# Two transformer blocks with attention, convolution, pooling and gated feed-forward layers

A Trainium2 kernel in Tile, and a series of changes to it. Each change is traced through the code, then its result is given.

The kernel runs two transformer blocks on 256 tokens, multiplying by weight tiles of up to 512 × 512 that are streamed from DRAM. Each weight tile is fetched on the sync queue into a `raw` slot and split in two units by ScalarE and VectorE into a high part `wh` and a remainder `wl`; three float32r products per block then accumulate in a PSUM `acc` tile. The main loop issues, per unit, the split of a unit `SPLIT_AHEAD` further on, on odd units a fetch `AHEAD` tiles further on, and then the matmuls. Side work such as transposes, attention heads and pooling sits in a heap; `now` gains one per `kk` pass and `run_due` runs at most two due tasks after a pass. The kernel enters `tc.manual_schedule()`, so engines follow the written order and wait on one another through data and slots.

## The inputs

The reference program's inputs, by name, type and shape:

~~~text
x: float32 [1, 256, 2048]
g_mix: float32 [1, 2048]
w_in: float32 [1, 2048, 10248]
b_f: float32 [1, 8]
b_gate: float32 [1, 4096]
conv_w: float32 [1, 3, 1024]
w_conv_out: float32 [1, 1024, 2048]
w_attn_out: float32 [1, 1024, 2048]
w_mix_out: float32 [1, 2048, 2048]
g_mlp: float32 [1, 2048]
w_ff1: float32 [1, 2048, 8192]
w_ff2: float32 [1, 8192, 2048]
g_final: float32 [2048]
attn_norm_g_2: float32 [1, 2048]
w_in_2: float32 [1, 2048, 4096]
q_norm_g_2: float32 [1, 128]
k_norm_g_2: float32 [1, 128]
rel_bias_2: float32 [8, 32]
pool_w_2: float32 [1, 4, 256, 256]
pool_scale_2: float32 [1, 1024]
w_out_2: float32 [1, 2048, 2048]
ffn_norm_g_2: float32 [1, 2048]
w_up_2: float32 [1, 2048, 11264]
conv_w_2: float32 [1, 3, 11264]
conv_b_2: float32 [1, 11264]
w_down_2: float32 [1, 5632, 2048]
~~~

## The kernel

This version passes the check below.

~~~python
import heapq
import math
from contextlib import ExitStack
import numpy as np
import concourse.bass as bass
import concourse.tile as tile
from concourse import mybir
from concourse._compat import with_exitstack
F32 = mybir.dt.float32
F32R = mybir.dt.float32r
AF = mybir.ActivationFunctionType
OP = mybir.AluOpType
AX = mybir.AxisListType
PSUM = bass.MemoryType.PSUM
DRAM = bass.MemoryType.DRAM
P = 128
T = 256
TB = T // P
D = 2048
NH = 8
W1 = 1024
FF1 = 8192
FF2 = 5632
EPS = 1e-6
NEG = -1e30
CW = 512
MAXCOL = 384
C_IDENT, C_TRI, C_MASK, C_OH, C_MG = 0, 128, 256, 384, 768
C_ALL = C_MG + 4 * 384
def shape_constants():
    c = np.zeros((P, C_ALL), np.float32)
    i = np.arange(P)
    c[:, C_IDENT:C_IDENT + P] = np.eye(P)
    c[:, C_TRI:C_TRI + P] = i[:, None] <= i[None, :]
    c[:, C_MASK:C_MASK + P] = np.where(i[None, :] <= i[:, None], 0.0, NEG)
    n = np.maximum(np.arange(T), 16).astype(np.float32)
    steps = np.log(n / np.float32(16)) / np.float32(math.log(64)) * np.float32(16)
    bucket = np.where(np.arange(T) < 16, np.arange(T), np.minimum(16 + steps.astype(np.int32), 31))
    for m in range(383):
        dist = 255 - m
        if dist >= 0:
            c[bucket[dist], C_OH + m] = 1.0
        else:
            c[32, C_OH + m] = NEG
    s, t = np.arange(T)[:, None], np.arange(T)[None, :]
    for g, w in enumerate((2, 4, 8, 16)):
        mean = np.where((s <= t) & (s > t - w), 1.0 / np.minimum(t + 1, w), 0.0) - (s == t)
        c[:, C_MG + g * 384:C_MG + g * 384 + 256] = mean[:P]
        c[:, C_MG + g * 384 + 256:C_MG + (g + 1) * 384] = mean[P:, P:]
    return c
@with_exitstack
def tile_two_blocks(
    ctx: ExitStack, tc: tile.TileContext,
    x, g_mix, w_in, b_f, b_gate, conv_w, w_conv_out, w_attn_out, w_mix_out, g_mlp, w_ff1, w_ff2,
    g_final, attn_norm_g_2, w_in_2, q_norm_g_2, k_norm_g_2, rel_bias_2, pool_w_2, pool_scale_2,
    w_out_2, ffn_norm_g_2, w_up_2, conv_w_2, conv_b_2, w_down_2, cst, out,
):
    nc = tc.nc
    V, S, TE = nc.vector, nc.scalar, nc.tensor
    def pool(name, bufs, space=None):
        kw = {"space": space} if space else {}
        return ctx.enter_context(tc.tile_pool(name=name, bufs=bufs, **kw))
    const = pool("const", 1)
    raw_p = pool("raw", 4)
    wh_p = pool("wh", 3)
    wl_p = pool("wl", 3)
    k_p = pool("kk", 11)
    z_p = pool("z", 4)
    s_p = pool("s", 2)
    pt_p = pool("pt", 3)
    bg_p = pool("bg", 2)
    st_p = pool("st", 4)
    dr_p = pool("dr", 1, DRAM)
    acc_p = pool("acc", 2, PSUM)
    tr_p = pool("tr", 4, PSUM)
    ctx.enter_context(tc.manual_schedule())
    tasks, seq, now, ready = [], [0], [0], set()
    def later(delay, fn, *keys):
        seq[0] += 1
        heapq.heappush(tasks, (now[0] + delay, seq[0], fn, keys))
    def run_one():
        _, _, fn, keys = heapq.heappop(tasks)
        fn()
        ready.update(keys)
    def run_due(most=2):
        while tasks and most and tasks[0][0] <= now[0]:
            run_one()
            most -= 1
    def need(key):
        while key not in ready:
            run_one()
    xs = [const.tile([P, TB, CW], F32, name=f"x{n}") for n in range(4)]
    xr = x[0].rearrange("(b p) d -> p b d", p=P)
    cc = const.tile([P, 384], F32, name="cc")
    gm_rows = const.tile([16, P], F32, name="gm_rows")
    nc.scalar.dma_start(cc, cst[:, 0:384])
    nc.sync.dma_start(xs[0], xr[:, :, 0:CW])
    nc.scalar.dma_start(gm_rows, g_mix[0].rearrange("(b c) -> b c", c=P))
    ident = cc[:, C_IDENT:C_IDENT + P]
    tri = cc[:, C_TRI:C_TRI + P]
    mask = cc[:, C_MASK:C_MASK + P]
    chunks, before = [], {}
    def add_chunk(w, row0s, c0, ncol, acts, evac):
        chunks.append((w, row0s, c0, ncol, acts, evac))
    K = {}
    def kt_tile(key):
        K[key] = k_p.tile([P, 2, 4, T], F32R, tag="k", name="k_" + key.replace(" ", "_"))
        return K[key]
    def split_out(key, j, n, p, scales=None):
        if key not in K:
            kt_tile(key)
        k = K[key]
        if scales is None:
            S.copy(k[:, 0, j:j + n, :], p)
            V.tensor_tensor(out=k[:, 1, j:j + n, :], in0=p, in1=k[:, 0, j:j + n, :].bitcast(F32), op=OP.subtract)
            return
        for i in range(n):
            S.activation(k[:, 0, j + i, :], p[:, i, :], AF.Copy, scale=scales[i])
            V.scalar_tensor_tensor(out=k[:, 1, j + i, :], in0=p[:, i, :], scalar=scales[i],
                                   in1=k[:, 0, j + i, :].bitcast(F32), op0=OP.mult, op1=OP.subtract)
    def transposed(z, use, delay, keys=(), gap=1):
        def task(b):
            p = tr_p.tile([P, 2, T], F32, tag="tr", name="p_t")
            for j in range(2):
                for tb in range(TB):
                    TE.transpose(p[:, j, tb * P:(tb + 1) * P], z[:, tb, (2 * b + j) * P:(2 * b + j + 1) * P], ident)
            use(b, p)
        for b in range(2):
            mine = [k for i, k in enumerate(keys) if i // 2 == b]
            later(delay + gap * b, lambda b=b: task(b), *mine)
    def group_keys(key):
        return [f"{key} {j}" for j in range(4)]
    ehalf = const.tile([P, 8], F32, name="ehalf")
    V.memset(ehalf, -0.5)
    def rstd(y, total, width, n):
        v = st_p.tile([P, 8], F32, tag="sv", name="sv")[:, :n]
        t = st_p.tile([P, 8], F32, tag="stt", name="stt")[:, :n]
        V.tensor_scalar(v, total, 1.0 / width, EPS, op0=OP.mult, op1=OP.add)
        nc.gpsimd.tensor_tensor(out=y, in0=v, in1=ehalf[:, :n], op=OP.pow)
        V.tensor_tensor(out=t, in0=y, in1=y, op=OP.mult)
        V.tensor_tensor(out=t, in0=t, in1=v, op=OP.mult)
        V.tensor_scalar(t, t, -0.5, 1.5, op0=OP.mult, op1=OP.add)
        V.tensor_tensor(out=y, in0=y, in1=t, op=OP.mult)
    def squares(part, n):
        for tb in range(TB):
            junk = s_p.tile([P, CW], F32, tag="junk", name="junk", bufs=1)
            S.activation(junk, xs[n][:, tb, :], AF.Square, accum_out=part[:, tb, n:n + 1])
    def rstd_of(part, name):
        tot = st_p.tile([P, 2], F32, tag="tot", name="tot")
        V.tensor_reduce(tot, part, AX.X, OP.add)
        y = const.tile([P, 2], F32, name=name)
        rstd(y, tot, D, 2)
        return y
    def part_tile(name):
        return const.tile([P, TB, 4], F32, name=name)
    R = {}
    def to_acts(name, n, gcol, delay):
        key = f"{name}{n}"
        def use(b, p):
            split_out(key, 2 * b, 2, p, [gcol[:, 4 * n + 2 * b + i:4 * n + 2 * b + i + 1] for i in range(2)])
        transposed(xs[n], use, delay, group_keys(key))
    gm = const.tile([P, 16], F32, name="gm")
    def gm_cols():
        p = tr_p.tile([P, 2, T], F32, tag="tr", name="p_t")
        TE.transpose(p[:, 0, 0:16], gm_rows, ident[0:16, 0:16])
        V.tensor_copy(gm, p[:, 0, 0:16])
    vcol = const.tile([P, 10, 16], F32, name="vcol")
    VEC = {"g_mlp": 0, "g_final": 1, "attn_g": 2, "ffn_g": 3, "cw0": 4, "cw1": 5, "cw2": 6, "ps": 7, "qn": 8, "kn": 9}
    def col(name, i):
        return vcol[:, VEC[name], i:i + 1]
    ccol = const.tile([P, 4, 88], F32, name="ccol")
    gfa = const.tile([P, 16], F32, name="gfa")
    bfb = const.tile([P, NH], F32, name="bfb")
    def load_vectors():
        rows = k_p.tile([16, 10, P], F32, tag="k", name="vrows")
        V.memset(rows, 0.0)
        for name, ap in (("g_mlp", g_mlp), ("g_final", g_final), ("attn_g", attn_norm_g_2), ("ffn_g", ffn_norm_g_2)):
            ap = ap if name == "g_final" else ap[0]
            nc.gpsimd.dma_start(rows[:, VEC[name], :], ap.rearrange("(b c) -> b c", c=P))
        nc.gpsimd.dma_start(rows[0:8, 4:7, :], conv_w[0].rearrange("j (b c) -> b j c", c=P))
        nc.gpsimd.dma_start(rows[0:8, 7, :], pool_scale_2[0].rearrange("(b c) -> b c", c=P))
        nc.gpsimd.dma_start(rows[0:1, 8, :], q_norm_g_2)
        nc.gpsimd.dma_start(rows[0:1, 9, :], k_norm_g_2)
        nc.gpsimd.dma_start(bfb, bass.AP(tensor=b_f.tensor, offset=b_f.offset, ap=[[0, P], [1, NH]]))
        def task():
            p = tr_p.tile([P, 512], F32, tag="tr", name="p_v")
            for i in range(10):
                TE.transpose(p[:, i * 16:(i + 1) * 16], rows[:, i, :], ident[0:16, 0:16])
            V.tensor_copy(vcol, p[:, 0:160].rearrange("p (a b) -> p a b", b=16))
            V.tensor_scalar(vcol[:, VEC["qn"], 0:1], vcol[:, VEC["qn"], 0:1], P ** -0.5, None, op0=OP.mult)
            V.tensor_tensor(out=gfa, in0=vcol[:, VEC["g_final"], :], in1=vcol[:, VEC["attn_g"], :], op=OP.mult)
        later(8, task, "vcol")
    def load_conv_vectors():
        rows = z_p.tile([88, 4, P], F32, tag="z", name="crows")
        nc.gpsimd.dma_start(rows[:, 0:3, :], conv_w_2[0].rearrange("j (b c) -> b j c", c=P))
        nc.gpsimd.dma_start(rows[:, 3, :], conv_b_2[0].rearrange("(b c) -> b c", c=P))
        def task():
            p = tr_p.tile([P, 512], F32, tag="tr", name="p_v")
            for i in range(4):
                TE.transpose(p[:, i * 88:(i + 1) * 88], rows[:, i, :], ident[0:88, 0:88])
            V.tensor_copy(ccol, p[:, 0:352].rearrange("p (a b) -> p a b", b=88))
        later(8, task, "ccol")
    AT = {}
    def head_scores(blk, h, key):
        half, hh = divmod(h, 4)
        qk = AT[blk, "qk", half]
        nb = AT[blk, "nb", half]
        s = s_p.tile([P, CW], F32, tag="s", name="s_att")[:, 0:MAXCOL]
        p = tr_p.tile([P, 512], F32, tag="tr", name="p_s")
        TE.matmul(p[:, 0:P], qk[:, 0, hh, 0:P], qk[:, 1, hh, 0:P], start=True, stop=True)
        TE.matmul(p[:, P:3 * P], qk[:, 0, hh, P:T], qk[:, 1, hh, :], start=True, stop=True)
        if blk == 1:
            c = AT["c"]
            V.scalar_tensor_tensor(out=s[:, 0:P], in0=p[:, 0:P], scalar=c[:, 0, h:h + 1], in1=nb[:, hh, 0:P],
                                   op0=OP.add, op1=OP.add)
            V.scalar_tensor_tensor(out=s[:, P:], in0=p[:, P:MAXCOL], scalar=c[:, 1, h:h + 1], in1=nb[:, hh, P:],
                                   op0=OP.add, op1=OP.add)
        else:
            V.tensor_tensor(out=s, in0=p[:, 0:MAXCOL], in1=nb[:, hh, :], op=OP.add)
        st = st_p.tile([P, 6], F32, tag="sm", name="sm")
        cols = (slice(0, P), slice(P, MAXCOL))
        for i in range(2):
            V.tensor_reduce(st[:, i:i + 1], s[:, cols[i]], AX.X, OP.max, negate=True)
        for i in range(2):
            S.activation(s[:, cols[i]], s[:, cols[i]], AF.Exp, bias=st[:, i:i + 1], accum_out=st[:, 2 + i:3 + i])
        V.reciprocal(st[:, 4:6], st[:, 2:4])
        for i in range(2):
            V.tensor_scalar(s[:, cols[i]], s[:, cols[i]], st[:, 4 + i:5 + i], None, op0=OP.mult)
        def turn():
            p = tr_p.tile([P, 512], F32, tag="tr", name="p_p")
            for i in range(3):
                TE.transpose(p[:, i * P:(i + 1) * P], s[:, i * P:(i + 1) * P], ident)
            pt = pt_p.tile([P, MAXCOL], F32, tag="pt", name="pt")
            S.copy(pt, p[:, 0:MAXCOL])
            AT[blk, "pt", h] = pt
        later(4, turn, key)
    def head_values(blk, h):
        need(f"{blk}pt{h}")
        half, hh = divmod(h, 4)
        v, pt = AT[blk, "v"], AT[blk, "pt", h]
        p = tr_p.tile([P, 2, T], F32, tag="tr", name="p_t")
        TE.matmul(p[:, 0, :], v[:, 0, h * P:(h + 1) * P], pt[:, 0:T], start=True, stop=False)
        TE.matmul(p[:, 0, P:T], v[:, 1, h * P:(h + 1) * P], pt[:, T:MAXCOL], start=False, stop=True)
        split_out(f"{blk}a{half}", hh, 1, p[:, 0:1, :])
    def head_task(blk, h, delay):
        later(delay, lambda: head_scores(blk, h, f"{blk}pt{h}"))
    def qk_use(blk, half, which, scale=None):
        def use(b, p):
            if (blk, "qk", half) not in AT:
                AT[blk, "qk", half] = k_p.tile([P, 2, 4, T], F32, tag="k", name="k_qk")
            o = AT[blk, "qk", half][:, which, 2 * b:2 * b + 2, :]
            if scale is None:
                S.copy(o, p)
            else:
                S.activation(o, p, AF.Copy, scale=scale)
        return use
    hT = lambda name: [f"{name}{n}" for n in range(4)]
    part0 = part_tile("part0")
    lf = const.tile([P, TB, NH], F32, name="lf")
    def evac_v(i):
        def evac(acc):
            if i == 0:
                AT[1, "v"] = k_p.tile([P, TB, W1], F32, tag="k", name="k_v")
            v = AT[1, "v"]
            c0, c1 = i * 344, min(i * 344 + 344, W1)
            for tb in range(TB):
                S.activation(v[:, tb, c0:c1], acc[:, tb, 0:c1 - c0], AF.Copy, scale=R["r1"][:, tb:tb + 1])
            if i == 2:
                forget(acc[:, :, 336:344])
        return evac
    def forget(lg):
        a = st_p.tile([P, TB, NH], F32, tag="lfa", name="lfa")
        for tb in range(TB):
            V.scalar_tensor_tensor(out=lf[:, tb, :], in0=lg[:, tb, :], scalar=R["r1"][:, tb:tb + 1], in1=bfb,
                                   op0=OP.mult, op1=OP.add)
        m = st_p.tile([P, TB, NH], F32, tag="lfm", name="lfm")
        V.tensor_scalar(m, lf, 0.0, None, op0=OP.min)
        V.scalar_tensor_tensor(out=a, in0=m, scalar=2.0, in1=lf, op0=OP.mult, op1=OP.subtract)
        S.activation(a, a, AF.Exp)
        S.activation(a, a, AF.Ln, bias=1.0)
        V.tensor_tensor(out=lf, in0=m, in1=a, op=OP.subtract)
        later(3, cumulated)
    def cumulated():
        p = tr_p.tile([P, 512], F32, tag="tr", name="p_c")
        ones = const.tile([P, P], F32, name="ones")
        V.memset(ones, 1.0)
        TE.matmul(p[:, 0:8], tri, lf[:, 0, :], start=True, stop=True)
        TE.matmul(p[:, 8:16], ones, lf[:, 0, :], start=True, stop=False)
        TE.matmul(p[:, 8:16], tri, lf[:, 1, :], start=False, stop=True)
        c = const.tile([P, TB, NH], F32, name="c")
        V.tensor_copy(c, p[:, 0:16].rearrange("p (a b) -> p a b", b=NH))
        AT["c"] = c
        q = tr_p.tile([P, 512], F32, tag="tr", name="p_c")
        TE.matmul(q[0:8, 0:P], lf[:, 0, :], tri, start=True, stop=True)
        TE.matmul(q[0:8, P:T], lf[:, 0, :], ones, start=True, stop=False)
        TE.matmul(q[0:8, P:T], lf[:, 1, :], tri, start=False, stop=True)
        cn = s_p.tile([NH, T], F32, tag="s", name="cn")
        S.mul(cn, q[0:8, 0:T], -1.0)
        cd = dr_p.tile([NH, T], F32, name="cd")
        nc.gpsimd.dma_start(cd, cn)
        for half in range(2):
            nb = k_p.tile([P, 4, MAXCOL], F32, tag="k", name="k_nb")
            o = cd.offset + half * 4 * T
            nc.gpsimd.dma_start(nb[:, :, 0:P], bass.AP(tensor=cd.tensor, offset=o, ap=[[0, P], [T, 4], [1, P]]))
            nc.gpsimd.dma_start(nb[:, :, P:MAXCOL], bass.AP(tensor=cd.tensor, offset=o, ap=[[0, P], [T, 4], [1, T]]))
            for c0 in (0, T):
                V.tensor_tensor(out=nb[:, :, c0:c0 + P], in0=nb[:, :, c0:c0 + P],
                                in1=mask[:, None, :].to_broadcast([P, 4, P]), op=OP.add)
            AT[1, "nb", half] = nb
    def evac_scaled(rname, then, mult=None):
        def evac(acc):
            z = z_p.tile([P, TB, CW], F32, tag="z", name="z")
            for tb in range(TB):
                S.activation(z[:, tb, :], acc[:, tb, :], AF.Copy, scale=R[rname][:, tb:tb + 1])
            then(z)
        return evac
    def q1_done(half):
        def then(z):
            transposed(z, qk_use(1, half, 0), 2)
        return then
    def k1_done(half):
        def then(z):
            transposed(z, qk_use(1, half, 1), 2)
            for i in range(4):
                h = 4 * half + i
                head_task(1, h, 5 + 7 * i)
                later(5 + 7 * i + 6, lambda h=h: head_values(1, h), f"1a{half} {i}")
        return then
    CV = {}
    def evac_u(half):
        def evac(acc):
            z = CV["cc", half]
            for tb in range(TB):
                V.scalar_tensor_tensor(out=z[:, tb, :], in0=acc[:, tb, :], scalar=R["r1"][:, tb:tb + 1],
                                       in1=z[:, tb, :], op0=OP.mult, op1=OP.mult)
            cv = z_p.tile([P, 4, T], F32, tag="z", name="z_cv")
            CV["y", half] = cv
            def use(b, p):
                for j in range(2):
                    i = 2 * b + j
                    ch = half * 4 + i
                    conv3(cv[:, i, :], p[:, j, :], [col(f"cw{t}", ch) for t in range(3)], 0.0)
            transposed(z, use, 2)
        return evac
    def conv3(o, u, w, bias):
        S.activation(o, u, AF.Identity, bias=bias, scale=w[2])
        V.scalar_tensor_tensor(out=o[:, 1:T], in0=u[:, 0:T - 1], scalar=w[1], in1=o[:, 1:T], op0=OP.mult, op1=OP.add)
        V.scalar_tensor_tensor(out=o[:, 2:T], in0=u[:, 0:T - 2], scalar=w[0], in1=o[:, 2:T], op0=OP.mult, op1=OP.add)
    def split_sb(key, j, n, a):
        if key not in K:
            kt_tile(key)
        k = K[key]
        S.copy(k[:, 0, j:j + n, :], a)
        V.tensor_tensor(out=k[:, 1, j:j + n, :], in0=a, in1=k[:, 0, j:j + n, :].bitcast(F32), op=OP.subtract)
    def cb_done(half):
        def then(z):
            cv = CV["y", half]
            def use(b, p):
                a = cv[:, 2 * b:2 * b + 2, :]
                V.tensor_tensor(out=a, in0=a, in1=p, op=OP.mult)
                split_sb(f"cy{half}", 2 * b, 2, a)
            transposed(z, use, 2, group_keys(f"cy{half}"))
        return then
    GT = {}
    def bcast_row(ap1d, c0, n):
        t = bg_p.tile([P, CW], F32, tag="bg", name="bg")
        nc.gpsimd.dma_start(t[:, 0:n], bass.AP(tensor=ap1d.tensor, offset=ap1d.offset + c0, ap=[[0, P], [1, n]]))
        return t
    def evac_gate(which, n):
        def evac(acc):
            z = z_p.tile([P, TB, CW], F32, tag="z", name="z_g")
            b = GT.pop(("b", which, n))
            for tb in range(TB):
                V.scalar_tensor_tensor(out=z[:, tb, :], in0=acc[:, tb, :], scalar=R["r1"][:, tb:tb + 1], in1=b,
                                       op0=OP.mult, op1=OP.add)
            S.activation(z, z, AF.Sigmoid)
            GT[which, n] = z
        return evac
    def evac_co(n):
        def evac(acc):
            z = GT["c", n]
            V.tensor_tensor(out=z, in0=z, in1=acc, op=OP.mult)
        return evac
    def evac_ao(n):
        def evac(acc):
            z, za = GT.pop(("c", n)), GT.pop(("a", n))
            V.tensor_tensor(out=za, in0=za, in1=acc, op=OP.mult)
            V.tensor_tensor(out=z, in0=z, in1=za, op=OP.add)
            transposed(z, lambda b, p: split_out(f"mg{n}", 2 * b, 2, p), 2, group_keys(f"mg{n}"))
        return evac
    def evac_add(n, then=None):
        def evac(acc):
            V.tensor_tensor(out=xs[n], in0=xs[n], in1=acc, op=OP.add)
            if then:
                then(n)
        return evac
    def next_acts(name, gfn, part, rname):
        def then(n):
            if n == 0:
                need("vcol")
            to_acts(name, n, gfn(), 2)
            squares(part, n)
            if n == 3:
                R[rname] = rstd_of(part, rname)
        return then
    def evac_ff(key):
        def evac(acc):
            z = z_p.tile([P, TB, CW], F32, tag="z", name="z_f")
            for tb in range(TB):
                S.activation(z[:, tb, :], acc[:, tb, :], AF.Relu, scale=R["r2"][:, tb:tb + 1])
            V.tensor_tensor(out=z, in0=z, in1=z, op=OP.mult)
            transposed(z, lambda b, p: split_out(key, 2 * b, 2, p), 2, group_keys(key))
        return evac
    part2, part3 = part_tile("part2"), part_tile("part3")
    def close_block(n):
        to_acts("i", n, gfa, 2)
        squares(part2, n)
        if n == 3:
            R["rf"] = rstd_of(part2, "rf")
            for m in range(4):
                later(5 + m, lambda m=m: final_norm(m))
    def final_norm(m):
        b = bcast_row(g_final, m * CW, CW)
        for tb in range(TB):
            V.scalar_tensor_tensor(out=xs[m][:, tb, :], in0=xs[m][:, tb, :], scalar=R["rf"][:, tb:tb + 1], in1=b,
                                   op0=OP.mult, op1=OP.mult)
        squares(part3, m)
        if m == 3:
            y = rstd_of(part3, "r3")
            V.tensor_tensor(out=y, in0=y, in1=R["rf"], op=OP.mult)
            R["r3"] = y
            ready.add("r3")
    def headnorm(z):
        sq = z_p.tile([P, TB, CW], F32, tag="z", name="z_sq")
        V.tensor_tensor(out=sq, in0=z, in1=z, op=OP.mult)
        tot = st_p.tile([P, 8], F32, tag="hn", name="hn")
        y = st_p.tile([P, 8], F32, tag="hy", name="hy")
        V.tensor_reduce(tot, sq.rearrange("p b (h d) -> p (b h) d", d=P), AX.X, OP.add)
        rstd(y, tot, P, 8)
        zz = z.rearrange("p b (h d) -> p (b h) d", d=P)
        V.tensor_tensor(out=zz, in0=zz, in1=y[:, :, None].to_broadcast([P, 8, P]), op=OP.mult)
    def q2_done(half):
        def then(z):
            headnorm(z)
            transposed(z, qk_use(2, half, 0, col("qn", 0)), 4)
        return then
    def k2_done(half):
        def then(z):
            headnorm(z)
            transposed(z, qk_use(2, half, 1, col("kn", 0)), 4)
            if half == 0:
                rel_bias_tiles()
            for i in range(4):
                h = 4 * half + i
                head_task(2, h, 7 + 7 * i)
                later(7 + 7 * i + 6, lambda h=h: head_values(2, h), f"2a{half} {i}")
        return then
    def rel_bias_rows():
        oh = s_p.tile([33, 384], F32, tag="s", name="oh")
        nc.gpsimd.dma_start(oh, cst[0:33, C_OH:C_OH + 384])
        rb = const.tile([33, NH], F32, name="rb")
        V.memset(rb[32:33, :], 1.0)
        nc.gpsimd.dma_start(rb[0:32, :], rel_bias_2.rearrange("h b -> b h"))
        def task():
            p = tr_p.tile([P, 512], F32, tag="tr", name="p_b")
            TE.matmul(p[0:8, 0:384], rb, oh, start=True, stop=True)
            e = s_p.tile([NH, 384], F32, tag="s", name="e")
            V.tensor_copy(e, p[0:8, 0:384])
            ed = dr_p.tile([NH, P * CW], F32, name="ed")
            nc.gpsimd.dma_start(bass.AP(tensor=ed.tensor, offset=ed.offset, ap=[[P * CW, NH], [CW + 1, P], [1, 383]]),
                                e[:, None, 0:383].to_broadcast([NH, P, 383]))
            AT["ed"] = ed
        later(8, task, "ed")
    def rel_bias_tiles():
        ed = AT["ed"]
        for half in range(2):
            nb = k_p.tile([P, 4, MAXCOL], F32, tag="k", name="k_nb")
            o = ed.offset + half * 4 * P * CW + 127
            for c0, o, n in ((0, o + P, P), (P, o, T)):
                nc.gpsimd.dma_start(nb[:, :, c0:c0 + n],
                                    bass.AP(tensor=ed.tensor, offset=o, ap=[[CW, P], [P * CW, 4], [1, n]]))
            AT[2, "nb", half] = nb
    def v2_done(half):
        def evac(acc):
            need("r3")
            if half == 0:
                AT[2, "v"] = k_p.tile([P, TB, W1], F32, tag="k", name="k_v")
            v = AT[2, "v"]
            for tb in range(TB):
                S.activation(v[:, tb, half * CW:(half + 1) * CW], acc[:, tb, :], AF.Copy, scale=R["r3"][:, tb:tb + 1])
        return evac
    PW = {}
    def load_pool(half):
        raw = raw_p.tile([P, 2, 2, T], F32, tag="raw", name="raw_pw")
        nc.sync.dma_start(raw, pool_w_2[0, 2 * half:2 * half + 2].rearrange("g (k p) c -> p g k c", p=P))
        mg = z_p.tile([P, 2, 384], F32, tag="z", name="mg")
        c0 = C_MG + 2 * half * 384
        nc.gpsimd.dma_start(mg, cst[:, c0:c0 + 768].rearrange("p (g c) -> p g c", c=384))
        PW["mg"], PW["raw"] = mg, raw
    def p2_done(half):
        def then(z):
            mg, raw = PW["mg"], PW["raw"]
            def mix(gg):
                p = tr_p.tile([P, 2, T], F32, tag="tr", name="p_t")
                for j in range(2):
                    c0 = (2 * gg + j) * P
                    TE.matmul(p[:, j, :], z[:, 0, c0:c0 + P], mg[:, gg, 0:T], start=True, stop=False)
                    TE.matmul(p[:, j, P:T], z[:, 1, c0:c0 + P], mg[:, gg, T:MAXCOL], start=False, stop=True)
                split_out(f"m{half}", 2 * gg, 2, p)
            def project():
                pw = k_p.tile([P, 2, 2, 2, T], F32R, tag="k", name="k_pw")
                wh, wl = pw[:, 0], pw[:, 1]
                S.copy(wh, raw)
                V.tensor_tensor(out=wl, in0=raw, in1=wh.bitcast(F32), op=OP.subtract)
                k = K[f"m{half}"]
                for gg in range(2):
                    p = tr_p.tile([P, 2, T], F32, tag="tr", name="p_t")
                    for co in range(2):
                        n = 0
                        for kt in range(2):
                            for a, b in ((wh, 0), (wh, 1), (wl, 0)):
                                TE.matmul(p[:, co, :], a[:, gg, kt, co * P:(co + 1) * P], k[:, b, 2 * gg + kt, :],
                                          start=(n == 0), stop=(n == 5))
                                n += 1
                    g = 2 * half + gg
                    split_out(f"m{half}", 2 * gg, 2, p, [col("ps", 2 * g + i) for i in range(2)])
            for gg in range(2):
                later(2 + gg, lambda gg=gg: mix(gg))
            later(5, project, *group_keys(f"m{half}"))
        return then
    FU = {}
    def evac_up(which, j, key):
        def then(z):
            cv = z_p.tile([P, 4, T], F32, tag="z", name="z_cv")
            def use(b, p):
                a = cv[:, 2 * b:2 * b + 2, :]
                for i in range(2):
                    ch = (0 if which == "g" else 44) + 4 * j + 2 * b + i
                    conv3(a[:, i, :], p[:, i, :], [ccol[:, t, ch:ch + 1] for t in range(3)], ccol[:, 3, ch:ch + 1])
                if which == "g":
                    sg = s_p.tile([P, 2, T], F32, tag="s", name="sg")
                    S.activation(sg, a, AF.Sigmoid)
                    V.tensor_tensor(out=a, in0=a, in1=sg, op=OP.mult)
                else:
                    g = FU["g", j][:, 2 * b:2 * b + 2, :]
                    V.tensor_tensor(out=a, in0=a, in1=g, op=OP.mult)
                    split_sb(key, 2 * b, 2, a)
            if which == "g":
                FU["g", j] = cv
            transposed(z, use, 2, group_keys(key) if which == "v" else (), gap=2)
        return then
    G4 = [0, 512, 1024, 1536]
    wi = w_in[0]
    for i in range(3):
        add_chunk(wi, G4, 5120 + i * 344, 344, hT("h"), evac_v(i))
    for half in range(2):
        add_chunk(wi, G4, 3072 + half * CW, CW, hT("h"), evac_scaled("r1q", q1_done(half)))
        add_chunk(wi, G4, 4096 + half * CW, CW, hT("h"), evac_scaled("r1", k1_done(half)))
    for half in range(2):
        def keep_cc(z, half=half):
            CV["cc", half] = z
        add_chunk(wi, G4, 1024 + half * CW, CW, hT("h"), evac_scaled("r1", keep_cc))
        add_chunk(wi, G4, 2048 + half * CW, CW, hT("h"), evac_u(half))
        add_chunk(wi, G4, half * CW, CW, hT("h"), evac_scaled("r1", cb_done(half)))
    def load_bias(which, n):
        GT["b", which, n] = bcast_row(b_gate[0], (0 if which == "c" else D) + n * CW, CW)
    for n in range(4):
        before[len(chunks)] = lambda n=n: load_bias("c", n)
        add_chunk(wi, G4, 6152 + n * CW, CW, hT("h"), evac_gate("c", n))
        before[len(chunks)] = lambda n=n: load_bias("a", n)
        add_chunk(wi, G4, 8200 + n * CW, CW, hT("h"), evac_gate("a", n))
        add_chunk(w_conv_out[0], G4[:2], n * CW, CW, ["cy0", "cy1"], evac_co(n))
        add_chunk(w_attn_out[0], G4[:2], n * CW, CW, ["1a0", "1a1"], evac_ao(n))
    part1 = part_tile("part1")
    before[len(chunks)] = load_conv_vectors
    for n in range(4):
        add_chunk(w_mix_out[0], G4, n * CW, CW, hT("mg"),
                  evac_add(n, next_acts("f", lambda: vcol[:, VEC["g_mlp"], :], part1, "r2")))
    for blk in range(4):
        for i in range(4):
            j = 4 * blk + i
            add_chunk(w_ff1[0], G4, j * CW, CW, hT("f"), evac_ff(f"u{j}"))
        for n in range(4):
            add_chunk(w_ff2[0], [(4 * blk + i) * CW for i in range(4)], n * CW, CW, [f"u{4 * blk + i}" for i in range(4)],
                      evac_add(n, close_block if blk == 3 else None))
    wi2 = w_in_2[0]
    for half in range(2):
        if half == 0:
            before[len(chunks) + 1] = lambda: (need("r3"), need("ed"))
        add_chunk(wi2, G4, 2 * W1 + half * CW, CW, hT("i"), v2_done(half))
    for half in range(2):
        add_chunk(wi2, G4, half * CW, CW, hT("i"), evac_scaled("r3", q2_done(half)))
        add_chunk(wi2, G4, W1 + half * CW, CW, hT("i"), evac_scaled("r3", k2_done(half)))
    for half in range(2):
        before[len(chunks)] = lambda half=half: load_pool(half)
        add_chunk(wi2, G4, 3 * W1 + half * CW, CW, hT("i"), evac_scaled("r3", p2_done(half)))
    part4 = part_tile("part4")
    for n in range(4):
        add_chunk(w_out_2[0], [1024, 1536, 0, 512], n * CW, CW, ["m0", "m1", "2a0", "2a1"],
                  evac_add(n, next_acts("g", lambda: vcol[:, VEC["ffn_g"], :], part4, "r4")))
    outr = out[0].rearrange("(b p) d -> p b d", p=P)
    def store(n):
        nc.sync.dma_start(outr[:, :, n * CW:(n + 1) * CW], xs[n])
    j = 0
    for cnt in (4, 4, 3):
        js = list(range(j, j + cnt))
        j += cnt
        for jj in js:
            add_chunk(w_up_2[0], G4, jj * CW, CW, hT("g"), evac_scaled("r4", evac_up("g", jj, f"d{jj}")))
            add_chunk(w_up_2[0], G4, FF2 + jj * CW, CW, hT("g"), evac_scaled("r4", evac_up("v", jj, f"d{jj}")))
        for n in range(4):
            add_chunk(w_down_2[0], [jj * CW for jj in js], n * CW, CW, [f"d{jj}" for jj in js],
                      evac_add(n, store if j == 11 else None))
    wtiles = []
    for ci, (w, rows, c0, ncol, acts, evac) in enumerate(chunks):
        for gi, r0 in enumerate(rows):
            wtiles.append((ci, w, r0, c0, ncol, acts[gi], gi == 0, gi == len(rows) - 1, evac))
    units = [(ti, u) for ti in range(len(wtiles)) for u in range(2)]
    raws, split = {}, {}
    AHEAD, SPLIT_AHEAD = 4, 2
    def fetch(ti):
        _, w, r0, c0, ncol, *_ = wtiles[ti]
        raw = raw_p.tile([P, 4, CW], F32, tag="raw", name="raw")
        nc.sync.dma_start(raw[:, :, 0:ncol], w[r0:r0 + CW, c0:c0 + ncol].rearrange("(k p) c -> p k c", p=P))
        raws[ti] = raw
    def split_unit(ui):
        ti, u = units[ui]
        ncol = wtiles[ti][4]
        raw = raws[ti][:, 2 * u:2 * u + 2, 0:ncol]
        wh = wh_p.tile([P, 2, CW], F32R, tag="wh", name="wh")
        wl = wl_p.tile([P, 2, CW], F32R, tag="wl", name="wl")
        S.copy(wh[:, :, 0:ncol], raw)
        V.tensor_tensor(out=wl[:, :, 0:ncol], in0=raw, in1=wh[:, :, 0:ncol].bitcast(F32), op=OP.subtract)
        split[ui] = (wh, wl)
        if u == 1:
            raws.pop(ti)
    fetch(0)
    for n in range(1, 4):
        nc.sync.dma_start(xs[n], xr[:, :, n * CW:(n + 1) * CW])
    for ti in range(1, AHEAD):
        fetch(ti)
    gm_cols()
    for n in range(4):
        to_acts("h", n, gm, -10 + n)
    need("h0 3")
    for n in range(4):
        squares(part0, n)
    R["r1"] = rstd_of(part0, "r1")
    r1q = const.tile([P, 2], F32, name="r1q")
    V.tensor_scalar(r1q, R["r1"], P ** -0.5, None, op0=OP.mult)
    R["r1q"] = r1q
    for ui in range(SPLIT_AHEAD):
        split_unit(ui)
    load_vectors()
    rel_bias_rows()
    acc = None
    for ui, (ti, u) in enumerate(units):
        ci, w, r0, c0, ncol, act, first, last, evac = wtiles[ti]
        if ui + SPLIT_AHEAD < len(units):
            split_unit(ui + SPLIT_AHEAD)
        if u == 1 and ti + AHEAD < len(wtiles):
            fetch(ti + AHEAD)
        if first and u == 0:
            acc = acc_p.tile([P, TB, CW], F32, tag="acc", name="acc")
            if ci in before:
                before[ci]()
        wh, wl = split.pop(ui)
        for kk in range(2):
            kt = 2 * u + kk
            need(f"{act} {kt}")
            k = K[act]
            for tb in range(TB):
                xh, xl = (k[:, i, kt, tb * P:(tb + 1) * P] for i in range(2))
                o = acc[:, tb, 0:ncol]
                st, sp = first and kt == 0, last and kt == 3
                TE.matmul(o, xh, wh[:, kk, 0:ncol], start=st, stop=False)
                TE.matmul(o, xh, wl[:, kk, 0:ncol], start=False, stop=False)
                TE.matmul(o, xl, wh[:, kk, 0:ncol], start=False, stop=sp)
            now[0] += 1
            if not (last and kt == 3):
                run_due()
        if last and u == 1:
            evac(acc)
            run_due()
_INS = ['x', 'g_mix', 'w_in', 'b_f', 'b_gate', 'conv_w', 'w_conv_out', 'w_attn_out', 'w_mix_out', 'g_mlp',
        'w_ff1', 'w_ff2', 'g_final', 'attn_norm_g_2', 'w_in_2', 'q_norm_g_2', 'k_norm_g_2', 'rel_bias_2',
        'pool_w_2', 'pool_scale_2', 'w_out_2', 'ffn_norm_g_2', 'w_up_2', 'conv_w_2', 'conv_b_2', 'w_down_2']
def kernel(**inputs):
    import concourse.bacc as bacc
    from concourse.bass_utils import run_bass_kernel_spmd
    nc = bacc.Bacc("TRN2", target_bir_lowering=False, num_devices=1)
    arrays, args = {}, []
    given = {name: np.ascontiguousarray(inputs[name]) for name in _INS}
    given["cst"] = shape_constants()
    for name, a in given.items():
        arrays[f"in_{name}_dram"] = a
        args.append(nc.dram_tensor(f"in_{name}_dram", a.shape, mybir.dt.from_np(a.dtype), kind="ExternalInput").ap())
    args.append(nc.dram_tensor("out_0_dram", (1, T, D), F32, kind="ExternalOutput").ap())
    with tile.TileContext(nc) as tc:
        tile_two_blocks(tc, *args)
    r = run_bass_kernel_spmd(nc, [arrays], core_ids=[0])
    return r.results[0]["out_0_dram"]
~~~

## The check

Each version is built for the chip and then run in the instruction-level simulator with its race detector on. The run must end, and the outputs must be finite and agree with the reference within bounds. A version can fail by a data race (a PSUM bank conflict among them), a semaphore race, a deadlock, NaN or inf, wrong values, a read of memory that it has not written, or a refusal by the build. The simulator fills memory that was never written with NaN and refuses most reads of bytes that still belong to an earlier tile. Tile gives a tile its slot at its first write; tiles of one tag take their slots in the order in which the code first writes them, while other ready work may be reordered; a deadlock over slots is found when the kernel is built.

## Change 1, to the kernel above

~~~diff
--- before.py
+++ after.py
@@ -62,8 +62,8 @@
         return ctx.enter_context(tc.tile_pool(name=name, bufs=bufs, **kw))
     const = pool("const", 1)
     raw_p = pool("raw", 4)
-    wh_p = pool("wh", 3)
-    wl_p = pool("wl", 3)
+    wh_p = pool("wh", 4)
+    wl_p = pool("wl", 4)
     k_p = pool("kk", 11)
     z_p = pool("z", 4)
     s_p = pool("s", 2)
@@ -617,7 +617,7 @@
             wtiles.append((ci, w, r0, c0, ncol, acts[gi], gi == 0, gi == len(rows) - 1, evac))
     units = [(ti, u) for ti in range(len(wtiles)) for u in range(2)]
     raws, split = {}, {}
-    AHEAD, SPLIT_AHEAD = 4, 2
+    AHEAD, SPLIT_AHEAD = 4, 3
     def fetch(ti):
         _, w, r0, c0, ncol, *_ = wtiles[ti]
         raw = raw_p.tile([P, 4, CW], F32, tag="raw", name="raw")
~~~

The change raises `SPLIT_AHEAD` from 2 to 3 and gives `wh_p` and `wl_p` four slots each instead of three. Two things are to be checked: whether all SBUF pools together still fit in a partition with the two added 4 KiB slots, and whether the slots that `split_unit(ui + SPLIT_AHEAD)` takes were last read by matmuls already issued.

Per partition the pools take, in KiB: `const` about 21.2 (16 of it `x0` to `x3`), `raw` 4 × 8, `wh` and `wl` 4 × 4 each, `kk` 11 × 8, `z` 4 × 4, `s` with `junk` 3 × 2, `pt` 3 × 1.5, `bg` 2 × 2 and `st` 1.25. The sum is about 205 KiB. The Trainium skill, page "SBUF — State Buffer", gives about 208 KiB usable on trn2, so the two added slots fit.

Units 0, 1 and 2 are split before the loop, and iteration 0 puts unit 3 in the fourth slot. After that, iteration `ui` finds units `ui`, `ui+1` and `ui+2` in three slots and gives unit `ui+3` the slot of unit `ui-1`. The last readers of that slot are the matmuls of iteration `ui-1`, all issued earlier. No split waits for a later matmul.

Raw data stays ahead too: in iteration 2t+1, unit 2t+4 reads raw tile t+2, and fetches through tile t+3 were issued in earlier iterations.

Verdict: it passes the check.

Result: the version passed the check.

## Change 2, to the kernel above

~~~diff
--- before.py
+++ after.py
@@ -506,13 +506,13 @@
                     c0 = (2 * gg + j) * P
                     TE.matmul(p[:, j, :], z[:, 0, c0:c0 + P], mg[:, gg, 0:T], start=True, stop=False)
                     TE.matmul(p[:, j, P:T], z[:, 1, c0:c0 + P], mg[:, gg, T:MAXCOL], start=False, stop=True)
-                split_out(f"m{half}", 2 * gg, 2, p)
+                split_out(f"mix{half}", 2 * gg, 2, p)
             def project():
-                pw = k_p.tile([P, 2, 2, 2, T], F32R, tag="k", name="k_pw")
-                wh, wl = pw[:, 0], pw[:, 1]
+                wh = wh_p.tile([P, 2, 2, T], F32R, tag="wh", name="pwh")
+                wl = wl_p.tile([P, 2, 2, T], F32R, tag="wl", name="pwl")
                 S.copy(wh, raw)
                 V.tensor_tensor(out=wl, in0=raw, in1=wh.bitcast(F32), op=OP.subtract)
-                k = K[f"m{half}"]
+                k = K[f"mix{half}"]
                 for gg in range(2):
                     p = tr_p.tile([P, 2, T], F32, tag="tr", name="p_t")
                     for co in range(2):
~~~

The change writes the pooled activations to a separate `mix{half}` tile and moves the split pool weights from `k_p` to the `wh` and `wl` tags. Two things are to be checked: whether `mix{half}` and `m{half}` fit together in the slots of `k_p`, and whether `pwh` and `pwl` can get slots when `project` runs without waiting on matmuls issued after its own.

When `project` of half 0 runs, `k_p` holds `i0` to `i3`, `k_v`, the second half's `k_qk` and `k_nb`, `2a0`, `2a1` and `mix0`: ten tiles. The first half's `k_qk` and `k_nb` had their last reader in `head_scores` for head 3. `m0` becomes the eleventh tile of eleven slots, so both fit.

`p2_done(0)` acts after unit 543, at `now` = 1088, and `later(5, project, *group_keys(f"m{half}"))` makes `project` due at 1093, after pass `kk` = 0 of unit 546. That iteration has already called `split_unit(548)`, so the three `wh` slots hold units 546, 547 and 548. `S.copy(wh, raw)` is the first write of `pwh` and waits for unit 546's slot.

That slot is released by unit 546's `kk` = 1 matmuls, issued after `project` returns. The Trainium skill, page "TensorE: Matmul & The Clock Gate", keeps matmuls in program order, so they stand behind the matmuls of `project`. Those read `pwh` and wait for the copy. The copy waits for unit 546, and the circle is closed with no `wh` slot free.

Verdict: it deadlocks.

Result: the version deadlocked.

~~~text
DeadlockException: Deadlock detected!
Tile raw_11015 (needed by I-11016, InstDMACopy from kernel.py::624) is waiting for a slot of tag 'raw' (without tag= or offset=, a tile's tag is its name) of pool 'raw' (bufs=4); all of that tag's slots are held by raw_10900, raw_10959, raw_pw_10782, raw_pw_10981.
Tile pwh_11064 (needed by I-11066, InstTensorCopy from kernel.py::513) is waiting for a slot of tag 'wh' of pool 'wh' (bufs=3); all of that tag's slots are held by wh_10976, wh_11011, wh_11041.
If the tiles on a line above must be live at the same time, raise bufs= for their tag or give some of them another tag.
  line 699, in kernel: with tile.TileContext(nc) as tc:
~~~

## Change 3, to the kernel above

~~~diff
--- before.py
+++ after.py
@@ -172,7 +172,7 @@
     gfa = const.tile([P, 16], F32, name="gfa")
     bfb = const.tile([P, NH], F32, name="bfb")
     def load_vectors():
-        rows = k_p.tile([16, 10, P], F32, tag="k", name="vrows")
+        rows = z_p.tile([16, 10, P], F32, tag="z", name="vrows")
         V.memset(rows, 0.0)
         for name, ap in (("g_mlp", g_mlp), ("g_final", g_final), ("attn_g", attn_norm_g_2), ("ffn_g", ffn_norm_g_2)):
             ap = ap if name == "g_final" else ap[0]
@@ -205,7 +205,7 @@
         half, hh = divmod(h, 4)
         qk = AT[blk, "qk", half]
         nb = AT[blk, "nb", half]
-        s = s_p.tile([P, CW], F32, tag="s", name="s_att")[:, 0:MAXCOL]
+        s = s_p.tile([P, MAXCOL], F32, tag="s", name="s_att")
         p = tr_p.tile([P, 512], F32, tag="tr", name="p_s")
         TE.matmul(p[:, 0:P], qk[:, 0, hh, 0:P], qk[:, 1, hh, 0:P], start=True, stop=True)
         TE.matmul(p[:, P:3 * P], qk[:, 0, hh, P:T], qk[:, 1, hh, :], start=True, stop=True)
@@ -235,7 +235,6 @@
             AT[blk, "pt", h] = pt
         later(4, turn, key)
     def head_values(blk, h):
-        need(f"{blk}pt{h}")
         half, hh = divmod(h, 4)
         v, pt = AT[blk, "v"], AT[blk, "pt", h]
         p = tr_p.tile([P, 2, T], F32, tag="tr", name="p_t")
~~~

The change moves `vrows` to the `z` tag, allocates `s_att` at `MAXCOL` columns, and drops the `need` call in `head_values`. Two things are to be checked: whether `turn` has stored `AT[blk, "pt", h]` before every `head_values` that reads it, and whether `vrows` can share `z_p`, whose slots take the largest tile's size, within SBUF and without blocking later `z` tiles.

`head_task` puts `head_scores` at some step d, and the matching `head_values` is queued for d + 6. `head_scores` ends with `later(4, turn, key)`, so `turn` falls at d + 4 if the scores run on time. `run_due` serves two tasks per step. Block 1 has scores at 85, 92, 99, 106, 117, 124, 131 and 138, with `q1_done(1)` transposes at 98 and 99. Block 2 has scores at 1047, 1054, 1061, 1068, 1079, 1086, 1093 and 1100, transposes at 1060 and 1061, `mix` at 1090 and 1091, `project` at 1093. No step collects more than two tasks, so each `turn` stores its entry two steps before the reader.

`vrows` takes 10 × 128 × 4 = 5120 bytes, so four `z` slots grow from 16 to 20 KiB. All pools then sum to about 201 KiB, under the roughly 208 KiB usable. `vrows` is the first `z` tile, and its transposes run in the task due at 8. The next `z` tile is written by `evac_scaled` at 64, so nothing is blocked.

`s_att` shrinks to 1536 bytes, but only columns 0 to 383 were ever used.

Verdict: it passes the check.

Result: the version passed the check.

## Change 4, to the kernel above

~~~diff
--- before.py
+++ after.py
@@ -273,12 +273,11 @@
         for tb in range(TB):
             V.scalar_tensor_tensor(out=lf[:, tb, :], in0=lg[:, tb, :], scalar=R["r1"][:, tb:tb + 1], in1=bfb,
                                    op0=OP.mult, op1=OP.add)
-        m = st_p.tile([P, TB, NH], F32, tag="lfm", name="lfm")
-        V.tensor_scalar(m, lf, 0.0, None, op0=OP.min)
-        V.scalar_tensor_tensor(out=a, in0=m, scalar=2.0, in1=lf, op0=OP.mult, op1=OP.subtract)
-        S.activation(a, a, AF.Exp)
+        V.tensor_scalar(a, lf, 0.0, None, op0=OP.abs_max)
+        S.activation(a, a, AF.Exp, scale=-1.0)
         S.activation(a, a, AF.Ln, bias=1.0)
-        V.tensor_tensor(out=lf, in0=m, in1=a, op=OP.subtract)
+        V.tensor_scalar(lf, lf, 0.0, None, op0=OP.min)
+        V.tensor_tensor(out=lf, in0=lf, in1=a, op=OP.subtract)
         later(3, cumulated)
     def cumulated():
         p = tr_p.tile([P, 512], F32, tag="tr", name="p_c")
@@ -466,9 +465,8 @@
             TE.matmul(p[0:8, 0:384], rb, oh, start=True, stop=True)
             e = s_p.tile([NH, 384], F32, tag="s", name="e")
             V.tensor_copy(e, p[0:8, 0:384])
-            ed = dr_p.tile([NH, P * CW], F32, name="ed")
-            nc.gpsimd.dma_start(bass.AP(tensor=ed.tensor, offset=ed.offset, ap=[[P * CW, NH], [CW + 1, P], [1, 383]]),
-                                e[:, None, 0:383].to_broadcast([NH, P, 383]))
+            ed = dr_p.tile([NH, 384], F32, name="ed")
+            nc.gpsimd.dma_start(ed, e)
             AT["ed"] = ed
         later(8, task, "ed")
     def rel_bias_tiles():
@@ -506,13 +504,13 @@
                     c0 = (2 * gg + j) * P
                     TE.matmul(p[:, j, :], z[:, 0, c0:c0 + P], mg[:, gg, 0:T], start=True, stop=False)
                     TE.matmul(p[:, j, P:T], z[:, 1, c0:c0 + P], mg[:, gg, T:MAXCOL], start=False, stop=True)
-                split_out(f"m{half}", 2 * gg, 2, p)
+                split_out(f"mix{half}", 2 * gg, 2, p)
             def project():
-                pw = k_p.tile([P, 2, 2, 2, T], F32R, tag="k", name="k_pw")
-                wh, wl = pw[:, 0], pw[:, 1]
+                wh = wh_p.tile([P, 2, 2, T], F32R, tag="wh", name="pwh")
+                wl = wl_p.tile([P, 2, 2, T], F32R, tag="wl", name="pwl")
                 S.copy(wh, raw)
                 V.tensor_tensor(out=wl, in0=raw, in1=wh.bitcast(F32), op=OP.subtract)
-                k = K[f"m{half}"]
+                k = K[f"mix{half}"]
                 for gg in range(2):
                     p = tr_p.tile([P, 2, T], F32, tag="tr", name="p_t")
                     for co in range(2):
~~~

The change rewrites the log-sigmoid in `forget` with `abs_max`, stores `ed` as one 384-column row per head, and moves pool weights to `wh`/`wl` with a separate `mix{half}` tile. Two things are to be checked: whether `pwh` and `pwl` get slots without waiting on matmuls issued after those of `project`, and whether the offsets and strides in `rel_bias_tiles` match the layout of `ed`.

`p2_done(0)` acts when unit 543 is done, and `now` is then 1088, two steps per unit. `project` is due five steps later, at 1093, which falls between the two `kk` passes of unit 546. Iteration 546 has already split unit 548, so units 546, 547 and 548 occupy all three `wh` slots. The first write of `pwh`, `S.copy(wh, raw)`, needs one of them.

The earliest to go is unit 546's, once its `kk` = 1 matmuls have read it. These are issued after the matmuls of `project`, and matmuls start in program order. The matmuls of `project` read `pwh`, so they wait for the copy, the copy waits for unit 546, and unit 546 waits for them. The slots cannot be released.

`ed` now has 8 × 384 = 3072 elements, while `rel_bias_tiles` keeps partition step 512 and head step `P * CW` = 65536 from offset 255. Head 1 would start at 65791, past the end. This is a second fault, in the addresses read; the deadlock is found while building, before the simulator reads any.

Verdict: it deadlocks.

Result: the version deadlocked.

~~~text
DeadlockException: Deadlock detected!
Tile raw_11014 (needed by I-11015, InstDMACopy from kernel.py::622) is waiting for a slot of tag 'raw' (without tag= or offset=, a tile's tag is its name) of pool 'raw' (bufs=4); all of that tag's slots are held by raw_10899, raw_10958, raw_pw_10781, raw_pw_10980.
Tile pwh_11063 (needed by I-11065, InstTensorCopy from kernel.py::511) is waiting for a slot of tag 'wh' of pool 'wh' (bufs=3); all of that tag's slots are held by wh_10975, wh_11010, wh_11040.
If the tiles on a line above must be live at the same time, raise bufs= for their tag or give some of them another tag.
  line 697, in kernel: with tile.TileContext(nc) as tc:
~~~
